# A change to a kernel

A Trainium2 kernel in raw Bass. Each change is traced through the code before it is run; then its result is given, and at the end why.

## The inputs

From the reference program:

~~~python
D_MODEL = 1024
BATCH = 1
SEQ = 256
DEPTH = 1
MLSTM_HEADS = 4
MLSTM_HEAD_DIM = D_MODEL // 8
MLSTM_WIDTH = MLSTM_HEADS * MLSTM_HEAD_DIM
HGRN_HEADS = 4
HGRN_HEAD_DIM = D_MODEL // 8
HGRN_WIDTH = HGRN_HEADS * HGRN_HEAD_DIM
MIX_WIDTH = MLSTM_WIDTH + HGRN_WIDTH
CONV_WIDTH = 4
MLSTM_CHUNK = 64
HGRN_CHUNK = 16
D_FF = ((8 * D_MODEL // 3 + 255) // 256) * 256
FFN_RESIDUAL_WEIGHT = 0.5
EPS = 1e-6
N_MOD = 9
M_NEG = -1e30
PROJ_SPLITS = [MLSTM_WIDTH, MLSTM_WIDTH, MLSTM_WIDTH, MLSTM_WIDTH, 2 * MLSTM_HEADS,
               HGRN_WIDTH, HGRN_WIDTH, HGRN_WIDTH, HGRN_WIDTH]
PROJ_WIDTH = sum(PROJ_SPLITS)
PROJ_IDX = list(np.cumsum(PROJ_SPLITS)[:-1])
CHUNK = 64
Q_BLOCK = 128
FOX_HEADS = 8
FOX_HEAD_DIM = 64
FOX_WIDTH = FOX_HEADS * FOX_HEAD_DIM
RWKV_HEADS = 8
RWKV_HEAD_DIM = 64
RWKV_WIDTH = RWKV_HEADS * RWKV_HEAD_DIM
W_LORA = 64
A_LORA = 64
G_LORA = 128
GN_EPS = 64e-5
PEER_HEADS = 8
PEER_N_KEYS = 128
PEER_N_EXPERTS = PEER_N_KEYS * PEER_N_KEYS
def setup_inputs(seed=0):
    out = dict(first_inputs(seed))
    for name, value in second_inputs(seed + 1).items():
        if name != "x":
            out[name + "_2"] = value
    return out
def setup_inputs(seed=0):
    import zlib
    import numpy as np
    out = dict(_drawn_inputs(seed))
    spreads = {}
    factors = {'ffn1_pre_g': 3.673,
     'ffn1_post_g': 4.79,
     'mix_post_g': 2.893,
     'mlstm_conv_b': 8.0,
     'mlstm_norm_g': 3.788,
     'hgrn_norm_g': 3.726,
     'ffn2_pre_g': 4.123,
     'ffn2_post_g': 5.045,
     'fox_f_bias_2': 35.128,
     'rwkv_w2_2': 8.0,
     'rwkv_k_k_2': 44.794,
     'rwkv_k_a_2': 4.348,
     'rwkv_ln_g_2': 5.377,
     'rwkv_ln_b_2': 45.225,
     'ln1_b_2': 3.945,
     'ln2_b_2': 5.685}
    for name, (base, spread) in spreads.items():
        noise = np.random.default_rng([zlib.crc32(name.encode()), seed]).standard_normal(out[name].shape)
        drawn = base * np.exp(spread * noise) if base else spread * noise
        out[name] = __import__('jax').numpy.asarray(drawn.astype(out[name].dtype))
    for name, factor in factors.items():
        out[name] = (out[name] * factor).astype(out[name].dtype)
    return out
~~~

## The kernel

This version passes the check below. Parts that the changes do not touch are left out, as marked.

~~~python
from contextlib import ExitStack
import concourse.bass as bass
import numpy as np
from concourse import mybir
ALU = mybir.AluOpType
ACT = mybir.ActivationFunctionType
F32 = mybir.dt.float32
F32R = mybir.dt.float32r
BF16 = mybir.dt.bfloat16
U32 = mybir.dt.uint32
AX_X = mybir.AxisListType.X
P = 128
S, D, F = 256, 1024, 2816
TT, KT, FT = S // P, D // P, F // P
# ... lines 15 to 30 left out
SLOTS, CHUNK = 4, 2048
# ... lines 32 to 80 left out
    return np.ascontiguousarray(np.concatenate(list(parts.values()), axis=1)), where
# ... lines 82 to 86 left out
class Banks:
    def __init__(self, banks, done, free):
        self.banks, self.done, self.free = banks, done, free
# ... lines 90 to 95 left out
    def evacuated(self, pe):
        c = self.filled
        pe.wait_ge(self.free, c.at(c.n + 4))
# ... lines 99 to 101 left out
    def get(self, eng):
        c = self.emptied
        eng.wait_ge(self.done, c.at(c.n + 1))
        c.n += 1
        return self.banks[(c.n - 1) % 4]
# ... lines 107 to 109 left out
def loop(eng, total, unroll, body, counts):
    passes = total // unroll
    if passes > 1:
        starts = [c.n for c, _ in counts]
# ... lines 114 to 125 left out
def program(nc, dram, out, where):
    ctx = ExitStack()
    with ctx:
        sems = {}
        stream = dram["stream"]
        def sem(name):
            if name not in sems:
                sems[name] = ctx.enter_context(nc.semaphore(name))
            return sems[name]
        def sb(name, shape, dt=F32):
            return ctx.enter_context(nc.sbuf_tensor(name, shape, dt))
        sizes = {"arena3": FT * S, "arena4": 6 * D, "arena5": 7 * D, "arena1": N_MOD * D, "arena2": 6 * D}
        shared = {"ring": SLOTS * CHUNK, "yT": KT * S, "yb": TT * D, "field": sum(sizes.values()), "tiny": 512}
# ... lines 139 to 146 stand in the diff
            return field[:, start:start + sizes[name]]
        arena1, arena2, arena3, arena4, arena5 = [arena(f"arena{i}") for i in range(1, 6)]
        yb = yb[:, :].rearrange("p (t d) -> p t d", t=TT)
        ring = ring_flat[:, :].rearrange("p (g n) -> p g n", g=SLOTS)
        ring_r = ring_flat_r[:, :].rearrange("p (g n) -> p g n", g=SLOTS)
        yT = yT_flat[:, :].rearrange("p (k s) -> p k s", s=S)
        y_rest, y_top = [x[:, :].rearrange("p (t k s) -> p t k s", t=TT, s=P) for x in (yT_r, yb_r)]
        n_const = max(b for _, b in where["const"].values())
# ... lines 155 to 158 left out
        n_cols = max(b for _, b in where["cols"].values())
# ... lines 160 to 166 left out
        A = Banks(banks[:4], sem("act_bank_filled"), sem("act_bank_free"))
        V = Banks(banks[4:], sem("dve_bank_filled"), sem("dve_bank_free"))
        mod = arena1[:, :].rearrange("p (m d) -> p m d", m=N_MOD)
        gains = arena2[:, :].rearrange("p (m d) -> p m d", m=6)
        hT = arena3[:, :].rearrange("p (f s) -> p f s", s=S)
        hT_r = arena3_r[:, :].rearrange("p (f s) -> p f s", s=S)
        sgate = arena4[:, 0:4 * S].rearrange("p (j s) -> p j s", j=4)
        HALF = CHUNK // 2
        def halves(*places):
            return [arena[:, at:at + HALF] for arena, at in places]
        top_slots = {
            "ffn": [halves((arena4_r, 2048), (arena4_r, 3072)), halves((arena4_r, 4096), (arena4_r, 5120)),
                    halves((arena2_r, 0), (arena2_r, 1024))],
# ... lines 180 to 185 stand in the diff
                  "mix2": ((arena2, arena2_r, 2048), halves((arena2_r, 4096), (arena4_r, 1024))),
                  "peer": ((arena5, arena5_r, 4096), top_slots["peer"][0])}
        def own_chunk(tag):
# ... lines 189 to 194 stand in the diff
        act_junk = arena4[:, 0:D]
        SH1, SC1, G1, SH2, SC2, G2, SH3, SC3, G3 = range(N_MOD)
        ident = cst("ident")
        ones_32 = tiny[:, KT * 32:KT * 32 + 32]
        turned_at = {}
        landed = [sem(f"chunk_landed{j}") for j in range(SLOTS)]
        begun = sem("chunk_begun")
        chunks = Count()
# ... lines 203 to 213 left out
        def next_chunk(pe):
            g = chunks.n
            n = 16 * (g // SLOTS + 1)
            pe.wait_ge(landed[g % SLOTS], n if chunks.term is None else chunks.term * (16 // SLOTS) + n)
            chunks.n += 1
            return ring[:, g % SLOTS, :]
        top_chunks, rest_chunks = Count(), Count()
        weights_split = sem("weights_split")
        weight_splits = {"dve": Count(), "pe": Count(), "act": Count()}
        stage_of = {}
        def split_stage(who, stage):
            stage_of[who] = (stage, weight_splits[who].n)
        def split_stage_behind_own(who, stage):
            stage_of[who] = (stage, weight_splits[who].n - 1)
        def slot_of(who):
            stage, base = stage_of[who]
            return top_slot(stage, weight_splits[who].n - 1 - base)
        def top_chunk_act(act, gap=0):
            g = top_chunks.n
            n = 16 * (g // SLOTS + 1)
            act.wait_ge(landed[g % SLOTS], n if top_chunks.term is None else top_chunks.term * (16 // SLOTS) + n)
            act.wait_ge(begun, top_chunks.at(g - gap))
            top_chunks.n += 1
# ... lines 237 to 253 stand in the diff
            pe.wait_ge(weights_split, c.at(c.n))
            chunks.n += 1
            rest = ring_r[:, g % SLOTS, :].rearrange("p (k n) -> p k n", k=k_tiles)
            tops = [x.rearrange("p (k n) -> p k n", k=k_tiles // 2) for x in slot_of("pe")]
            return [(tops[k // (k_tiles // 2)][:, k % (k_tiles // 2), :], rest[:, k, :]) for k in range(k_tiles)]
        def own_top_act(act, tag):
            whole, _, tops = own_chunk(tag)
            act.wait_ge(sem(f"own_landed_{tag}"), 16)
            for i, top in enumerate(tops):
                nc.scalar.copy(top, whole[:, i * HALF:(i + 1) * HALF]).then_inc(sem(f"own_top_{tag}"), 1)
        def own_rest_pool(pool, tag):
            whole, rest, tops = own_chunk(tag)
            for i, top in enumerate(tops):
                half = slice(i * HALF, (i + 1) * HALF)
                pool.wait_ge(sem(f"own_top_{tag}"), i + 1)
                nc.gpsimd.tensor_tensor(rest[:, half], whole[:, half], top.bitcast(F32), ALU.subtract
                                        ).then_inc(sem(f"own_split_{tag}"), 1)
        def split_dve(top, rest, x):
            v(nc.vector.tensor_copy(top, x))
            return nc.vector.tensor_tensor(rest, x, top.bitcast(F32), ALU.subtract)
        def three_passes(pe, bank, stays, moves, start, stop):
            (s_top, s_rest), (m_top, m_rest) = stays, moves
            first = pe.matmul(bank, s_top, m_top, start=start, stop=False)
            pe.matmul(bank, s_top, m_rest, start=False, stop=False)
            return first, pe.matmul(bank, s_rest, m_top, start=False, stop=stop)
# ... lines 279 to 290 left out
        bank_roots, norm_roots, halves_added = ({"dve": 0, "act": 0} for _ in range(3))
# ... lines 292 to 325 left out
        def residual_dve(dve, t, g, need, tag):
# ... lines 327 to 338 left out
            nc.vector.tensor_tensor(xh[:, t, :], xh[:, t, :], yb[:, t, :], ALU.add).then_inc(sem(f"sum_{tag}"), 1)
# ... lines 340 to 379 left out
        def residual_halves_dve(dve, t, g, need, tag):
# ... lines 381 to 384 left out
            for n in range(2):
# ... lines 386 to 388 left out
                nc.vector.scalar_tensor_tensor(yb[:, t, at], V.banks[(first + 2 * t + n) % 4][:, :],
# ... lines 390 to 392 left out
                nc.vector.tensor_tensor(xh[:, t, at], xh[:, t, at], yb[:, t, at], ALU.add).then_inc(sem(f"sum_{tag}"), 1)
        def busy_pe(pe, queue, n):
            c = queue.filled
            pe.wait_ge(queue.free, c.at(c.n + 1))
            for _ in range(n):
                pe.matmul(queue.banks[c.n % 4][:, 0:P], ident, ident, start=True, stop=True)
        IN_HALVES = ("mix", "ffn2", "mix2", "peer")
        WAITED = {"mix": (0, 16, 0), "ffn2": (0, 14, 0), "mix2": (0, 6, 5), "merged": (0, 0, 3), "peer": (0, 13, 4),
                  "mixed": (0, 0, 0)}
        def turn_pe(pe, src, tag, ready=None):
            turned_at[tag] = A.filled.n
            for t in range(TT):
                busy_pe(pe, A, WAITED[tag][t])
                for k in range(0, KT, 4):
# ... lines 407 to 414 left out
        def turn_split_act(act, tokens=range(TT)):
            for t in tokens:
                for k in range(0, KT, 4):
                    bank = A.get(act)
                    nc.scalar.copy(y_top[:, t, k:k + 4, :], bank[:, :].rearrange("p (j s) -> p j s", j=4)
                                   ).then_inc(sem("y_top_ready"), 1)
        turns = Count()
        def turn_split_dve(dve, first_bank, parts=range(2 * TT)):
            for i in parts:
                t, k = i // 2, i % 2 * 4
                turns.n += 1
                dve.wait_ge(sem("y_top_ready"), turns.n)
# ... lines 427 to 438 stand in the diff
            for c in range(0, k_tiles, 4):
                w = next_chunk(pe)[:, :].rearrange("p (k n) -> p k n", k=4)
                for t in range(TT):
                    for k in range(4):
                        ins = pe.matmul(two[t][:, :], src[:, c + k, t * P:(t + 1) * P], w[:, k, :],
                                        start=(c + k == 0), stop=(c + k == k_tiles - 1))
                        if t == 0 and k == 0:
                            ins.then_inc(begun, 1)
                    if c + k == k_tiles - 1:
                        ins.then_inc(queue.done, 1)
        def staying_pe(pe, queue, src=None):
            src = yT if src is None else src
            bank = queue.take(pe)
            w = next_chunk(pe)[:, :].rearrange("p (k n) -> p k n", k=KT)
            for j in range(2):
                for k in range(KT):
                    ins = pe.matmul(bank[:, j * S:(j + 1) * S], w[:, k, j * P:(j + 1) * P], src[:, k, :],
                                    start=(k == 0), stop=(k == KT - 1))
                    if j == 0 and k == 0:
                        ins.then_inc(begun, 1)
            ins.then_inc(queue.done, 1)
        def moving_split_pe(pe, queue):
            two = [queue.take(pe), queue.take(pe)]
            for c in range(0, KT, 4):
                w = next_split_chunk(pe, 4)
                for t in range(TT):
                    for k in range(4):
                        first, last = three_passes(pe, two[t][:, :], (y_top[:, t, c + k, :], y_rest[:, t, c + k, :]), w[k],
                                                   c + k == 0, c + k == KT - 1)
                        if t == 0 and k == 0:
                            first.then_inc(begun, 1)
                    if c + k == KT - 1:
                        last.then_inc(queue.done, 1)
        def staying_split_pe(pe, queue, begins=1):
            bank = queue.take(pe)
            w = next_split_chunk(pe, KT)
            for j in range(2):
                for k in range(KT):
                    first, last = three_passes(pe, bank[:, j * S:(j + 1) * S].rearrange("p (t s) -> p t s", t=TT),
                                               [x[:, j * P:(j + 1) * P] for x in w[k]],
                                               (y_top[:, :, k, :], y_rest[:, :, k, :]), k == 0, k == KT - 1)
                    if j == 0 and k == 0:
                        first.then_inc(begun, begins)
            last.then_inc(queue.done, 1)
        def own_split_pe(pe, queue, tag):
            turned = turned_at[tag] + 8
            _, rest, tops = own_chunk(tag)
            rest = rest.rearrange("p (k n) -> p k n", k=KT)
            tops = [x.rearrange("p (k n) -> p k n", k=KT // 2) for x in tops]
# ... lines 488 to 490 left out
            for j in range(2):
                for k in range(KT):
                    if j == 0 and k == KT // 2:
                        pe.wait_ge(A.free, turned)
                    at = slice(j * P, (j + 1) * P)
                    _, last = three_passes(pe, bank[:, j * S:(j + 1) * S].rearrange("p (t s) -> p t s", t=TT),
# ... lines 497 to 521 stand in the diff
                    if t == c // 4:
                        first.then_inc(begun, 1)
                    if c:
                        last.then_inc(V.done, 1)
        V_seen, V_end, chunk_at = {}, {}, {"ffn1": 2 * 4}
        silu_c = tiny[:, 0:KT * 32].rearrange("p (k n) -> p k n", k=KT)
# ... lines 528 to 532 left out
        def partial(tile):
            if tile < ADA_FIRST:
                return arena3[:, tile * 512:(tile + 1) * 512]
            where, at = {10: (arena3, 2048), 12: (arena2, 0), 14: (arena2, 1024), 16: (arena2, 0)}[tile - tile % 2]
            return where[:, at + tile % 2 * 512:at + tile % 2 * 512 + 512]
        def first_rows_pe(pe, bank, tile, c):
            if c == 0:
                pe.matmul(bank[0:32, :], ones_32, arena1[:, tile * 512:(tile + 1) * 512], start=True, stop=False)
            w = next_chunk(pe)[:, :].rearrange("p (k n) -> p k n", k=4)
            for k in range(4):
                ins = pe.matmul(bank[32 * k:32 * k + 32, :], silu_c[:, 4 * c + k, :], w[:, k, :],
                                start=(c == 0 and k > 0), stop=(c == 1))
                if k == 0:
                    ins.then_inc(begun, 1)
            if c == 1:
                ins.then_inc(A.done, 1)
        def first_sum_pe(pe, bank, tile, queue=A):
            pe.matmul(bank[:, :], cst("ones"), partial(tile), start=True, stop=True).then_inc(queue.done, 1)
        def first_turn_pe(pe, bank, i):
            t, k = i % 2, i // 2 * 4
            pe.wait_ge(sem("y_ffn1"), i + 1)
            for j in range(4):
                ins = pe.transpose(bank[:, j * P:(j + 1) * P], yb[:, t, (k + j) * P:(k + j + 1) * P], ident)
            ins.then_inc(V.done, 1)
        def ada_groups_pe(pe, tile, halves=(0, 1)):
            if 0 in halves:
                ada_groups_pe.bank = A.take(pe)
            bank = ada_groups_pe.bank
            for c in halves:
                w = next_chunk(pe)[:, :].rearrange("p (k n) -> p k n", k=4)
                for k in range(4):
                    ins = pe.matmul(bank[32 * k:32 * k + 32, :], silu_c[:, 4 * c + k, :], w[:, k, :],
                                    start=(c == 0), stop=(c == 1 and k > 0))
                    if k == 0:
                        ins.then_inc(begun, 1)
# ... lines 568 to 571 left out
        def ada_sum_pe(pe, tile, but=0):
# ... lines 573 to 575 left out
        def ada_groups_act(act, tile):
            bank = A.get(act)
            nc.scalar.copy(partial(tile), bank[:, :]).then_inc(A.free, 1)
# ... lines 579 to 660 left out
        def first_turn_dve(dve, i):
# ... lines 662 to 665 left out
            nc.vector.tensor_tensor(y_rest[:, t, k:k + 4, :], bank[:, :].rearrange("p (j s) -> p j s", j=4),
                                    y_top[:, t, k:k + 4, :].bitcast(F32), ALU.subtract).then_inc(V.free, 1)
# ... lines 668 to 714 left out
        def row_sum_act(act, tile):
            bank = A.get(act)
            nc.scalar.copy(row(tile), bank[:, :]).then_inc(A.free, 1)
# ... lines 718 to 723 left out
        def ffn_pe(pe, tag):
# ... lines 725 to 747 left out
            four = [V.take(pe), V.take(pe)]
            def down_part(w, g, t):
                tokens = slice(t * P, (t + 1) * P)
                for k in range(2):
                    f = 2 * g + k
                    pe.wait_ge(sem(f"hidden_{tag}"), f + 1)
                    for n in range(2):
# ... lines 755 to 757 left out
                        if k == n == 0:
                            begins = first
# ... lines 760 to 763 left out
            begins = lambda g: 1 + (FT + g - 1 in hosting)
            for g in range(FT // 2 - 2):
                w = next_split_chunk(pe, 2)
                for t in range(TT):
# ... lines 768 to 770 left out
                    if t == 0:
                        first.then_inc(begun, begins(g))
# ... lines 773 to 777 left out
            for t in range(TT):
                for i in range(2):
                    first = down_part(last_two[i], FT // 2 - 2 + i, t)
                    if t == i:
                        first.then_inc(begun, 1)
            V_end[tag] = V.filled.n
        def first_top_act(act, stage, tag, gap=0):
# ... lines 785 to 797 left out
        def ffn_act(act, tag):
# ... lines 799 to 812 left out
            if tag == "ffn1":
                for i in range(FT):
# ... lines 815 to 817 left out
                    if i == 3:
                        act.dma_start(arena2[:, D:2 * D], dram["gains"][D:2 * D].partition_broadcast(P)).then_inc(sem("gains_in"), 16)
# ... lines 820 to 936 left out
        def narrow_sum_dve(dst, bank, bias):
            parts = bank[:, 0:32].rearrange("p (t x g) -> p t x g", t=TT, x=2)
            v(nc.vector.tensor_tensor(dst, parts[:, :, 0, :], bias.unsqueeze(1).broadcast_to([P, TT, 8]), ALU.add))
            nc.vector.tensor_tensor(dst, parts[:, :, 1, :], dst, ALU.add).then_inc(V.free, 1)
# ... lines 941 to 966 left out
        def mix_pe(pe):
# ... lines 968 to 992 left out
            def values_piece(i):
# ... lines 994 to 997 left out
                for k in range(KT):
# ... lines 999 to 1002 left out
                    if (i, k) in ((0, 0), (3, 4)):
                        first.then_inc(begun, 1)
# ... lines 1005 to 1081 left out
                    ada_groups_pe(pe, LOOPED[i])
                if i - 1 in LOOPED:
                    ada_sum_pe(pe, LOOPED[i - 1], but=3)
            read_out(HEADS * TT - 1)
# ... lines 1086 to 1093 stand in the diff
            turn_split_act(act, (1,))
            top_chunk_act(act)
            late_groups_act(act, "ffn1")
            act.wait_ge(sem("conv_pad"), 1)
            for c in range(4):
                bank = A.get(act)
                nc.scalar.copy(conv_in[:, 2 * c:2 * c + 2, PAD:], bank[:, :].rearrange("p (j s) -> p j s", j=2)
                               ).then_inc(A.free, 1)
                mark(f"conv_in{c}", A.free, 4 + A.emptied.n)
                top_chunk_act(act)
# ... lines 1104 to 1108 left out
            for c in range(2):
# ... lines 1110 to 1112 left out
                top_chunk_act(act)
            top_chunk_act(act)
# ... lines 1115 to 1120 left out
            for _ in range(4):
                top_chunk_act(act)
# ... lines 1123 to 1125 left out
            top_chunk_act(act)
# ... lines 1127 to 1152 left out
            def weights_turned(h):
                bank = A.get(act)
                nc.scalar.copy(sT[:, h % 2, :], bank[:, 0:3 * P]).then_inc(A.free, 1)
            weights_turned(0)
            a(nc.scalar.activation(f_tok[:, :, :], f_tok[:, :, :], ACT.Ln))
            nc.scalar.copy(lf_top, f_tok[:, :, :]).then_inc(sem("lf_top_ready"), 1)
# ... lines 1159 to 1174 left out
            for i in range(last + 1):
                if i < last:
                    decay_exp(i + 1)
                if i % TT:
                    bank = A.get(act)
                    nc.scalar.copy(cross[:, i // TT % 2, :], bank[:, 0:P]).then_inc(A.free, 1)
# ... lines 1181 to 1192 left out
                    act.wait_ge(sem("h_squared"), last - 1)
                    head_roots(8, last - 1).then_inc(sem("h_roots"), 1)
                if i in LOOPED:
                    ada_groups_act(act, LOOPED[i])
# ... lines 1197 to 1202 stand in the diff
            for i in range(last - 1):
                h, t = divmod(i, TT)
                at = yb[:, t, W1 + h * P:W1 + (h + 1) * P]
                ins = nc.scalar.activation(at, at, ACT.Copy, scale=head_rstd[:, 8 + i:9 + i])
            ins.then_inc(sem("h_scaled"), 1)
            a(head_square(last))
            head_roots(8 + last, 1).then_inc(sem("h_root"), 1)
# ... lines 1210 to 1216 stand in the diff
            bank_root_act(act, V_end["mix"], 1, BY_HALF)
            ada_groups_act(act, 16)
            turn_split_act(act, (0,))
            norm_root_act(act, 1, sem("sum_ffn2"), 2)
            tops_behind_own_act("ffn", "ffn2")
        def mix_pool(pool):
            pool.wait_ge(sem("masks_in"), 16)
            pool.wait_ge(begun, chunk_at["mix"] + 2)
# ... lines 1225 to 1227 left out
            for t in range(TT):
                nc.gpsimd.tensor_tensor(mixg[:, t, :], mixg[:, t, :], norms[:, 0:D], ALU.mult).then_inc(sem("gains_mixed"), 1)
            pool.wait_ge(sem("gains_mixed"), 2)
            pool.wait_ge(sem("m_rstd"), 1)
            for t in range(TT):
                y, gain = [x[:, t, 0:W1].rearrange("p (h w) -> p h w", w=P) for x in (yb, mixg)]
# ... lines 1234 to 1238 left out
        def mix_dve(dve):
            vec = nc.vector
            turn_split_dve(dve, turned_at["mix"], (1, 2, 3))
            vec.memset(conv_in[:, :, 0:PAD], 0.0).then_inc(sem("conv_pad"), 1)
            narrow_split_dve(col("w_mif"), "mix")
            rest_chunk_dve(dve)
# ... lines 1245 to 1248 left out
            rest_chunk_dve(dve)
# ... lines 1250 to 1303 left out
            for what, h in M_SEQ:
                if what == "S":
# ... lines 1306 to 1314 left out
                    vec.memset(tiny[:, 500:501], 0.0).then_inc(V.free, 1)
# ... lines 1316 to 1354 left out
            def take_out(i):
                h, t = divmod(i, TT)
                at = slice(W1 + h * P, W1 + (h + 1) * P)
                if i == 0:
                    dve.wait_ge(sem("gains_mixed"), 2)
                if i < last - 1:
                    dve.wait_ge(sem("h_squared"), i + 1)
                    bank = V.get(dve)
                    vec.tensor_tensor(yb[:, t, at], bank[:, 0:P], mixg[:, t, at], ALU.mult).then_inc(V.free, 1)
# ... lines 1364 to 1368 left out
                vec.scalar_tensor_tensor(yb[:, t, at], bank[:, 0:P], rstd, mixg[:, t, at], ALU.mult, ALU.mult
                                         ).then_inc(sem("y_mixed"), 1)
                dve.wait_ge(sem("y_mixed"), i - last + 2)
                vec.memset(tiny[:, 500:501], 0.0).then_inc(V.free, 1)
            decay(0)
            for i in range(last + 1):
# ... lines 1375 to 1380 left out
                    V.through(dve)
                    dve.wait_ge(sem("h_roots"), 1)
                    vec.reciprocal(head_rstd[:, 8:8 + last - 1], head_root[:, 8:8 + last - 1]).then_inc(sem("h_rstd"), 1)
                mask(i)
# ... lines 1385 to 1390 stand in the diff
            residual_dve(dve, 0, G2, BY_HALF, "ffn2")
            ahead_dve(dve, 0, SC3, "ffn2")
            normed_dve(0, SH3, "ffn2")
            residual_dve(dve, 1, G2, BY_HALF, "ffn2")
            ahead_dve(dve, 1, SC3, "ffn2")
            turn_split_dve(dve, turned_at["ffn2"], (0,))
# ... lines 1397 to 1399 left out
        gates2 = U(arena1, 0, 4).rearrange("p (t w) -> p t w", t=TT)
        fqk = U(arena1, 4, 2).rearrange("p (c s) -> p c s", s=S)
        fv = U(arena1, 6).rearrange("p (t w) -> p t w", t=TT)
        yf, yr = C4(U(arena1, 7)), C4(U(arena1, 8))
        fdm = arena2[:, 0:FOX_H * 384].rearrange("p (h s) -> p h s", h=FOX_H)
        past_masks = const[:, where["const"]["decay"][0]:where["const"]["keep"][1]]
        fsT = past_masks[:, 0:4 * 384].rearrange("p (b s) -> p b s", b=4)
        raw = arena3[:, 0:14 * (S + 1)].rearrange("p (c s) -> p c s", c=14)
        shifted = arena4[:, 0:14 * S].rearrange("p (c s) -> p c s", s=S)
        r_c, k_c, v_c = shifted[:, 0:4], shifted[:, 4:8], shifted[:, 8:12]
        wa, gl = shifted[:, 12], shifted[:, 13]
        lora = U(arena4, 4)
        lw, cs, cb, kk, ai, bonus, g_c = [C4(U(arena5, i)) for i in range(7)]
        kap, bet, kh, rh = lw, cb, kk, r_c
        ec, tmp = C4(U(arena3, 0)), C4(U(arena3, 1))
        f8 = tiny[:, 128:144].rearrange("p (t g) -> p t g", t=TT)
        f_ax, f_e, f_l, f_lf, f_b, f_x, f_nm, f_den, f_rec = [
            tiny[:, 144 + 16 * i:160 + 16 * i].rearrange("p (t h) -> p t h", t=TT) for i in range(9)]
        f_m = tiny[:, 304:320].rearrange("p (t h) -> p t h", t=TT)
# ... lines 1419 to 1423 left out
        LC, BD = [m4(arena2, 0, P), m4(arena1, 4096, P)], [m4(arena2, 512, P), m4(arena1, 4608, P)]
        v_bd, u_bd, GT = [[blocks4(arena2, at), blocks4(arena1, at + 4096)] for at in (1024, 1536, 2048)]
        Qp, u_st = [[m4(arena2, at, DH), m4(arena1, at + 4096, DH)] for at in (2560, 2816)]
        v_st, bet_st, kh_st = [[m4(arena2, at, DH), m4(arena3, at + 1024, DH)] for at in (3072, 3328, 3584)]
# ... lines 1428 to 1463 left out
        def fox_turn_act(act, s):
            for h in (s, s + 1):
                bank = A.get(act)
                nc.scalar.copy(fsT[:, h % 4, :], bank[:, 0:3 * P]).then_inc(A.free, 1)
# ... lines 1468 to 1597 left out
        def inverse_pe(pe, g, step):
            wait_emptied(pe, f"square{g}_{step - 1}")
            wait_emptied(pe, f"u{g}" if step == 1 else f"inverse{g}_{step - 1}")
# ... lines 1601 to 1717 left out
        def erased_act(act, g):
            bank = A.get(act)
            nc.scalar.copy(X[:, :, 0:DH], quad(bank[:, 0:256]))
            nc.scalar.copy(bet_st[g % 2], quad(bank[:, 256:512])).then_inc(A.free, 1)
            mark(f"erased{g}", A.free, 4 + A.emptied.n)
        def written_act(act, g):
            bank = A.get(act)
            nc.scalar.copy(kh_st[g % 2], quad(bank[:, 0:256]))
            nc.scalar.copy(v_st[g % 2], quad(bank[:, 256:512])).then_inc(A.free, 1)
            mark(f"written{g}", A.free, 4 + A.emptied.n)
        def power_act(act, step):
            bank = A.get(act)
            n = P if step < 3 else DH
            nc.scalar.copy(powers[step % 2][:, :, 0:n], quad(bank[:, :])[:, :, 0:n]).then_inc(A.free, 1)
        def read_act(act, n):
            bank = A.get(act)
            nc.scalar.copy(yr[:, :, n * CH:(n + 1) * CH], bank[:, 0:P].rearrange("p (q s) -> p q s", q=PAIRS)).then_inc(A.free, 1)
            mark(f"y_chunks{n // (GRP // SUB)}", A.free, 4 + A.emptied.n)
        def solve_act(act, g):
            bank = A.get(act)
            nc.scalar.copy(u_st[g % 2], quad(bank[:, :])[:, :, DH:P])
            nc.scalar.copy(w_st, quad(bank[:, :])[:, :, 0:DH]).then_inc(A.free, 1)
# ... lines 1740 to 1839 left out
        def mix2_pe(pe):
# ... lines 1841 to 1888 left out
            def fox_part(i):
# ... lines 1890 to 1892 left out
                if t == 0:
                    fox_chunk.append(next_chunk(pe)[:, :].rearrange("p (k n) -> p k n", k=4))
                bank = V.take(pe)
                for k in range(4):
                    ins = pe.matmul(bank[:, :], yf[:, k, t * P:(t + 1) * P], fox_chunk[n][:, k, :], start=(k == 0), stop=(k == 3))
                    if t == k == 0:
                        ins.then_inc(begun, 1)
# ... lines 1900 to 1902 left out
            chunk_two = [next_chunk(pe)[:, :].rearrange("p (k n) -> p k n", k=4) for _ in range(2)]
            def merge_part(n, t):
                bank = V.take(pe)
                for k in range(4):
                    ins = pe.matmul(bank[:, :], yr[:, k, t * P:(t + 1) * P], chunk_two[n][:, k, :], start=(k == 0), stop=(k == 3))
                    if k == 0 and t == n:
                        ins.then_inc(begun, 1)
# ... lines 1910 to 1912 left out
            group_squares_pe(pe, last)
            merge_part(1, 0)
            busy_pe(pe, V, 8)
            pe.wait_ge(sem("rw_out"), ROUNDS)
# ... lines 1917 to 1924 stand in the diff
            top_chunk_act(act)
            act.dma_start(lora, dram["lora"]).then_inc(sem("lora_in"), 16)
            for c in range(11):
                bank = A.get(act)
                if c < 7:
                    at = (2 * c - 2) % 14
                    nc.scalar.copy(raw[:, at:at + 2, 1:], two(bank)).then_inc(A.free, 1)
                    mark(f"raw{c}", A.free, 4 + A.emptied.n)
                else:
                    nc.scalar.copy(half(fqk, c - 7), two(bank)).then_inc(A.free, 1)
                top_chunk_act(act)
# ... lines 1936 to 1952 left out
                if c == 5:
                    for i in range(2):
                        bank = A.get(act)
                        nc.scalar.copy(half(g_c, i), two(bank)).then_inc(A.free, 1)
# ... lines 1957 to 1961 left out
            def gate2_act(n):
                for t in range(TT):
                    bank = A.get(act)
                    nc.scalar.copy(gates2[:, t, n * 512:(n + 1) * 512], bank[:, :]).then_inc(A.free, 1)
            fox_exp_act(act, 0)
            top_chunk_act(act)
            fox_turn_act(act, 0)
            top_chunk_act(act)
# ... lines 1970 to 1974 left out
            top_chunk_act(act)
            gate2_act(0)
            fox_turn_act(act, 2)
            top_chunk_act(act)
            fox_exp_act(act, 4)
            top_chunk_act(act)
            gate2_act(1)
            fox_turn_act(act, 4)
            top_chunk_act(act)
            fox_exp_act(act, 6)
            top_chunk_act(act)
            gate2_act(2)
            fox_turn_act(act, 6)
            top_chunk_act(act)
            gate2_act(3)
            for n in range(2):
                for t in range(TT):
                    at = gates2[:, t, n * D:(n + 1) * D]
                    act.wait_ge(A.free, 4 + A.emptied.n)
# ... lines 1994 to 2001 stand in the diff
            tops_behind_own_act("peer", "peer")
        lns = arena2[:, 0:2 * D].rearrange("p (m d) -> p m d", m=2)
        def mix2_dve(dve):
            vec = nc.vector
            turn_split_dve(dve, turned_at["mix2"])
            vec.memset(raw[:, :, 0:1], 0.0)
            narrow_split_dve(col("w_fox"), "mix2")
            rest_chunk_dve(dve)
# ... lines 2010 to 2022 left out
            rest_chunk_dve(dve)
            rest_chunk_dve(dve)
# ... lines 2025 to 2027 left out
            for c in (2, 3, 4):
                rest_chunk_dve(dve)
                ins = shift_dve(c)
            v(ins)
            rest_chunk_dve(dve)
# ... lines 2033 to 2113 left out
            def fox_part(i):
# ... lines 2115 to 2119 left out
                vec.tensor_tensor(yb[:, t, at], gates2[:, t, at], bank[:, :], ALU.mult).then_inc(V.free, 1)
            recurrence_dve(dve, fox_part)
            last = ROUNDS - 1
            part = U(arena5, 0).rearrange("p (j n) -> p j n", j=2)
            dve.wait_ge(sem("gates_ready"), 2)
            def merge_dve(n, t):
# ... lines 2126 to 2130 left out
                return vec.tensor_tensor(yb[:, t, at], yb[:, t, at], part[:, n, :], ALU.add)
# ... lines 2132 to 2134 left out
            group_centre_dve(dve, last)
            v(merge_dve(0, 0))
            group_variance_dve(dve, last)
            group_scale_dve(dve, last)
# ... lines 2139 to 2146 stand in the diff
            dve.wait_ge(sem("lns_in"), 16)
            for t in range(TT):
                layer_sum_dve(dve, t, 1, first, BY_HALF)
                centred_dve(dve, t, lns[:, 0, :])
# ... lines 2151 to 2180 left out
        behind = arena2_r[:, 6 * D - (sum(sizes.values()) - HID):6 * D]
# ... lines 2182 to 2213 left out
        def peer_pe(pe):
# ... lines 2215 to 2223 left out
            for t in range(TT):
                for h0 in range(0, NH2, 4):
# ... lines 2226 to 2228 left out
                    for h in range(h0, h0 + 4):
                        ins = pe.matmul(bank[:, (h - h0) * P:(h - h0 + 1) * P], qT[:, h, t * P:(t + 1) * P], keys[:, h, :],
                                        start=True, stop=True)
                        if t == h == 0:
                            ins.then_inc(begun, 1)
# ... lines 2234 to 2240 left out
            mixed = Count()
# ... lines 2242 to 2252 left out
            def u_tile(tile):
# ... lines 2254 to 2259 left out
                top, rest = [x[:, slot, :].rearrange("p (k n) -> p k n", k=KT) for x in (expert_top, expert_rest)]
# ... lines 2261 to 2294 left out
            four = [V.take(pe) for _ in range(4)]
            def v_tile(g, j):
# ... lines 2297 to 2300 left out
                pe.wait_ge(v_split, mixed.at(mixed.n))
                pe.wait_ge(h_split, mixed.at(mixed.n))
# ... lines 2303 to 2335 left out
        def peer_act(act):
            turn_split_act(act)
            top_chunk_act(act)
            for c in range(8):
                bank = A.get(act)
                nc.scalar.copy(qT[:, 2 * c:2 * c + 2, :], two(bank)).then_inc(A.free, 1)
# ... lines 2342 to 2344 left out
            def top_expert():
# ... lines 2346 to 2354 left out
                nc.scalar.copy(expert_top[:, n % E_SLOTS, :], expert_w[:, n % E_SLOTS, :]).then_inc(expert_top_ready, 1)
            act.wait_ge(begun, stream.shape[0] - len(own_at))
# ... lines 2357 to 2414 left out
        def pick_dve(dve, t):
# ... lines 2416 to 2420 left out
            halves = top_s.rearrange("p (h c) k -> p h c k", c=2)
# ... lines 2422 to 2442 left out
        def peer_dve(dve):
# ... lines 2444 to 2491 left out
            mixed = Count()
            def v_rests(g, j):
                slot = mixed.n % E_SLOTS
                mixed.n += 1
                dve.wait_ge(expert_top_ready, mixed.at(NKEY - len(PLAIN) + mixed.n))
# ... lines 2497 to 2579 left out
        def _(sp):
            sp.dma_start(cols[:, :], dram["cols"]).then_inc(sem("cols_in"), 16)
            for g in range(SLOTS):
                sp.dma_start(ring[:, g, :], stream[source[g]]).then_inc(landed[g], 16)
                if g == 1:
                    sp.dma_start(const[:, 0:2 * P], dram["const"][:, 0:2 * P]).then_inc(sem("const_in"), 16)
            for g in range(SLOTS, len(source)):
                if g == 40:
                    sp.dma_start(const[:, 2 * P:], dram["const"][:, 2 * P:]).then_inc(sem("masks_in"), 16)
                sp.wait_ge(begun, g - 2)
                if g - SLOTS in row_at:
                    sp.wait_ge(sem("row_step"), 4 * (row_at.index(g - SLOTS) + 1))
                sp.dma_start(ring[:, g % SLOTS, :], stream[source[g]]).then_inc(landed[g % SLOTS], 16)
# ... lines 2593 to 2595 left out
            sp.wait_ge(begun, len(source) - 3)
            sp.dma_start(numbers, dram["numbers"].partition_broadcast(P)).then_inc(sem("numbers_in"), 16)
            for g in range(E_SLOTS):
                sp.wait_ge(begun, len(source) - 2 + g // 2)
# ... lines 2600 to 2611 left out
        def _(pe):
# ... lines 2613 to 2619 left out
        def _(act):
            act.dma_start(xh[:, :, :], dram["x"].rearrange("b (t p) d -> p (b t) d", p=P)).then_inc(sem("x_in"), 16)
            act.dma_start(arena2[:, 0:D], dram["gains"][0:D].partition_broadcast(P)).then_inc(sem("first_gain_in"), 16)
# ... lines 2623 to 2630 left out
        def _(pool):
            for i, part in enumerate((slice(0, 512 * ADA_FIRST), slice(512 * ADA_FIRST, N_MOD * D))):
                nc.gpsimd.memset(arena1[:, part], 0.0).then_inc(sem("rows_zero"), 1)
                pool.wait_ge(sem("rows_zero"), i + 1)
                pool.dma_start(arena1[0:1, part], dram["ada_b"][part].partition_broadcast(1)).then_inc(sem(f"ada_b_in{i}"), 16)
# ... lines 2636 to 2641 left out
        def _(dve):
# ... lines 2643 to 2652 left out
def layout(inputs):
# ... lines 2654 to 2665 left out
    mixed = np.stack([ffn[0][:turns], ada[8:]], 1)
# ... lines 2667 to 2705 left out
~~~

## The check

Each version is built for the chip and then run in the instruction-level simulator with its race detector on. The run must end, and the outputs must be finite and agree with the reference within bounds. A version can fail by a data race, a semaphore race, a deadlock, NaN or inf, wrong values, a read of memory that it has not written, or a refusal by the build. The simulator fills memory that was never written with NaN and refuses most reads of bytes that still belong to an earlier tile. The race detector takes semaphore waits and drains, with what follows from them, as order. Queue order serves between TensorE's matmuls and transposes, except in the row-tile case below; on another engine it does not order a compute instruction's write after an earlier compute instruction's read, whatever the distance. It also counts as data races, when nothing orders them, two engines on one PSUM bank and 32-partition quadrant, reads included; two matmuls from different row tiles of one tiling mode into one bank and quadrant; and two Pool instructions in which different Q7 cores both read or both write the same 16 partitions, the cores being counted from each operand's start partition. A wait on an engine's compute instruction covers its earlier compute instructions. Most reads of SBUF or PSUM bytes last written under another tensor's name are refused, padding included.

## Change 1, to the kernel above

~~~diff
--- before.py
+++ after.py
@@ -139,8 +139,8 @@
         with ExitStack() as names:
             rounded = {name: names.enter_context(nc.sbuf_tensor(f"{name}_rounded", [P, n], F32R))
                        for name, n in [*list(shared.items())[:3], *sizes.items(), ("tiny", 512)]}
-        ring_flat_r, yT_r, yb_r, arena2_r, arena3_r, arena4_r, arena5_r, tiny_r = [
-            rounded[name] for name in ("ring", "yT", "yb", "arena2", "arena3", "arena4", "arena5", "tiny")]
+        ring_flat_r, yT_r, yb_r, arena1_r, arena2_r, arena3_r, arena4_r, arena5_r, tiny_r = [
+            rounded[name] for name in ("ring", "yT", "yb", "arena1", "arena2", "arena3", "arena4", "arena5", "tiny")]
         ring_flat, yT_flat, yb, field, tiny = [sb(name, [P, n]) for name, n in shared.items()]
         def arena(name):
             start = sum(list(sizes.values())[:list(sizes).index(name)])
@@ -180,6 +180,10 @@
             "mix": [halves((arena5_r, 0), (arena5_r, 1024)), halves((arena5_r, 2048), (arena5_r, 3072)),
                     None, halves((arena2_r, 0), (arena2_r, 1024))],
             "mix2": [halves((arena2_r, 3072), (arena2_r, 4096)), halves((arena2_r, 5120), (arena4_r, 5120))],
+            "w_out": [halves((arena4_r, 1024), (arena4_r, 2048)), halves((arena2_r, 0), (arena2_r, 1024)),
+                      halves((arena5_r, 2048), (arena5_r, 3072)), halves((arena5_r, 4096), (arena5_r, 5120))],
+            "w_o": [halves((arena2_r, 3072), (arena2_r, 4096)), halves((arena2_r, 5120), (arena4_r, 5120)),
+                    halves((arena1_r, 4096), (arena1_r, 5120)), halves((arena1_r, 6144), (arena1_r, 7168))],
             "peer": [halves((arena3_r, 0), (arena3_r, 1024)), halves((arena3_r, 2048), (arena3_r, 3072))]}
         own_at = {"mix": ((arena2, arena2_r, 3072), halves((arena2_r, 5120), (arena5_r, 5632))),
                   "ffn2": ((arena5, arena5_r, 0), top_slots["ffn"][0]),
@@ -189,6 +193,8 @@
             (place, place_r, at), tops = own_at[tag]
             return place[:, at:at + CHUNK], place_r[:, at:at + CHUNK], tops
         def top_slot(stage, i):
+            if stage in ("w_out", "w_o"):
+                return top_slots[stage][i]
             special = {("mix", 15): 3, ("ffn", FT + FT // 2 - 1): 2}
             return top_slots[stage][special.get((stage, i), i % 2)]
         hT_top = arena5_r[:, 0:FT * S].rearrange("p (f s) -> p f s", s=S)
@@ -237,17 +243,21 @@
             weight_splits["act"].n += 1
             for half, top in enumerate(slot_of("act")):
                 nc.scalar.copy(top, ring[:, g % SLOTS, half * HALF:(half + 1) * HALF]).then_inc(sem("weight_top_ready"), 1)
-        def rest_chunk_dve(dve):
-            g, c = rest_chunks.n, weight_splits["dve"]
-            rest_chunks.n += 1
-            c.n += 1
-            for i, top in enumerate(slot_of("dve")):
+        def rest_chunk_dve(dve, parts=range(2)):
+            c = weight_splits["dve"]
+            if 0 in parts:
+                rest_chunks.n += 1
+                c.n += 1
+            g = rest_chunks.n - 1
+            for i in parts:
+                top = slot_of("dve")[i]
                 half = slice(i * HALF, (i + 1) * HALF)
                 done = 2 * c.n - 1 + i
                 dve.wait_ge(sem("weight_top_ready"), done if c.term is None else c.term * 2 + done)
                 ins = nc.vector.tensor_tensor(ring_r[:, g % SLOTS, half], ring[:, g % SLOTS, half],
                                               top.bitcast(F32), ALU.subtract)
-            ins.then_inc(weights_split, 1)
+            if 1 in parts:
+                ins.then_inc(weights_split, 1)
         def next_split_chunk(pe, k_tiles):
             g, c = chunks.n, weight_splits["pe"]
             c.n += 1
@@ -427,12 +437,6 @@
                 bank = A.banks[(first_bank + i) % 4]
                 nc.vector.tensor_tensor(y_rest[:, t, k:k + 4, :], bank[:, :].rearrange("p (j s) -> p j s", j=4),
                                         y_top[:, t, k:k + 4, :].bitcast(F32), ALU.subtract).then_inc(A.free, 1)
-        def turn_act(act):
-            for t in range(TT):
-                for k in range(0, KT, 4):
-                    bank = A.get(act)
-                    nc.scalar.copy(yT[:, k:k + 4, t * P:(t + 1) * P],
-                                   bank[:, :].rearrange("p (j s) -> p j s", j=4)).then_inc(A.free, 1)
         def moving_pe(pe, queue, k_tiles=KT, src=None):
             src = yT if src is None else src
             two = [queue.take(pe), queue.take(pe)]
@@ -497,25 +501,27 @@
                                            (tops[k // 4][:, k % 4, at], rest[:, k, at]),
                                            (y_top[:, :, k, :], y_rest[:, :, k, :]), k == 0, k == KT - 1)
             last.then_inc(queue.done, 1)
-        def output_pe(pe):
+        def output_pe(pe, stage, tag):
+            chunk_at[stage] = chunks.n
+            split_stage("pe", stage)
             four = [V.take(pe) for _ in range(4)]
             def part(w, n, t, c):
                 for k in range(4):
-                    ins = pe.matmul(four[2 * t + n][:, :], yT[:, c + k, t * P:(t + 1) * P], w[:, k, :],
-                                    start=(c + k == 0), stop=(c + k == KT - 1))
+                    first, last = three_passes(pe, four[2 * t + n][:, :], (y_top[:, t, c + k, :], y_rest[:, t, c + k, :]), w[k],
+                                               c + k == 0, c + k == KT - 1)
                     if k == 0:
-                        first = ins
-                return first, ins
-            chunk = lambda: next_chunk(pe)[:, :].rearrange("p (k n) -> p k n", k=4)
+                        begins = first
+                return begins, last
             for c in (0, 4):
-                w = chunk()
+                w = next_split_chunk(pe, 4)
                 for t in range(TT):
+                    pe.wait_ge(A.free, turned_at[tag] + 4 + 2 * t + c // 4 + 1)
                     first, last = part(w, 0, t, c)
                     if t == 0:
                         first.then_inc(begun, 1)
                     if c:
                         last.then_inc(V.done, 1)
-            w = [chunk(), chunk()]
+            w = [next_split_chunk(pe, 4), next_split_chunk(pe, 4)]
             for t in range(TT):
                 for c in (0, 4):
                     first, last = part(w[c // 4], 1, t, c)
@@ -1086,8 +1092,7 @@
             pe.wait_ge(sem("m_normed"), 1)
             pe.wait_ge(sem("h_scaled"), 1)
             turn_pe(pe, yb, "mixed")
-            A.evacuated(pe)
-            output_pe(pe)
+            output_pe(pe, "w_out", "mixed")
             V_end["mix"] = V.filled.n
             ada_groups_pe(pe, BEHIND["mix"][0])
         def mix_act(act):
@@ -1197,6 +1202,11 @@
                 if i - 1 in LOOPED:
                     ada_sum_act(act, LOOPED[i - 1])
                     mark("looped_rows", A.free, 4 + A.emptied.n)
+                if i == last - 1:
+                    act.wait_ge(sem("gains_mixed"), 2)
+                    split_stage("act", "w_out")
+                    top_chunks.n = chunk_at["w_out"]
+                    top_chunk_act(act, 4)
             a(head_square(last - 1))
             head_roots(8 + last - 1, 1).then_inc(sem("h_root"), 1)
             act.wait_ge(sem("h_rstd"), 1)
@@ -1210,7 +1220,9 @@
             act.wait_ge(V.free, 4 + quad_at[last])
             act.dma_start(arena2[:, 3 * D:6 * D], dram["gains"][3 * D:6 * D].partition_broadcast(P)
                           ).then_inc(sem("late_gains_in"), 16)
-            turn_act(act)
+            turn_split_act(act)
+            for i in range(1, 4):
+                top_chunk_act(act, max(i - 1, 0))
             own_top_act(act, "ffn2")
             bank_root_act(act, V_end["mix"], 0, BY_HALF)
             norm_root_act(act, 0, sem("sum_ffn2"), 1)
@@ -1385,6 +1397,12 @@
                 if i:
                     take_out(i - 1)
             take_out(last)
+            split_stage("dve", "w_out")
+            rest_chunks.n = chunk_at["w_out"]
+            rest_chunk_dve(dve)
+            turn_split_dve(dve, turned_at["mixed"])
+            for _ in range(3):
+                rest_chunk_dve(dve)
             late_gate_dve(dve, G2, 1.0, 3, "ffn1")
             await_mark(dve, "looped_rows")
             v(nc.vector.scalar_tensor_tensor(mod[:, SC3, :], mod[:, SC3, :], 1.0, gains[:, 4, :], ALU.add, ALU.mult))
@@ -1917,8 +1935,7 @@
             for n in range(2):
                 merge_part(n, 1)
             turn_pe(pe, yb, "merged")
-            A.evacuated(pe)
-            output_pe(pe)
+            output_pe(pe, "w_o", "merged")
             V_end["mix2"] = V.filled.n
         def mix2_act(act):
             turn_split_act(act)
@@ -1994,8 +2011,13 @@
                     ins = nc.scalar.activation(at, at, ACT.Sigmoid)
                 ins.then_inc(sem("gates_ready"), 1)
             recurrence_act(act)
+            split_stage("act", "w_o")
+            top_chunks.n = chunk_at["w_o"]
+            top_chunk_act(act, 4)
             group_root_act(act, ROUNDS - 1)
-            turn_act(act)
+            turn_split_act(act)
+            for _ in range(3):
+                top_chunk_act(act, 4)
             act.dma_start(arena2[:, 0:2 * D], dram["lns"][0:2 * D].partition_broadcast(P)).then_inc(sem("lns_in"), 16)
             own_top_act(act, "peer")
             layer_norm_act(act, [(t, n) for n in range(2) for t in range(TT)])
@@ -2139,8 +2161,15 @@
             group_affine_dve(dve, last)
             group_gate_dve(dve, last)
             merge_dve(1, 0).then_inc(sem("y_merged"), 1)
+            split_stage("dve", "w_o")
+            rest_chunks.n = chunk_at["w_o"]
+            rest_chunk_dve(dve, (0,))
             v(merge_dve(0, 1))
+            rest_chunk_dve(dve, (1,))
             merge_dve(1, 1).then_inc(sem("y_merged"), 1)
+            turn_split_dve(dve, turned_at["merged"])
+            for _ in range(3):
+                rest_chunk_dve(dve)
             first = V_end["mix2"] - 4
             for t in range(TT):
                 layer_sum_dve(dve, t, 0, first, BY_HALF)
~~~

### Trace

1. The hunks in order.
- `arena1_r` names arena1 under the rounded type.
- `top_slots` gains `w_out` (arena4_r 1024–3072; arena2_r 0–2048; arena5_r 2048–4096; arena5_r 4096–6144) and `w_o` (arena2_r 3072–5120; arena2_r 5120–6144 with arena4_r 5120–6144; arena1_r 4096–6144; arena1_r 6144–8192).
- `top_slot` indexes these four directly.
- `rest_chunk_dve` can do one half at a time; `weights_split` is raised with half 1.
- `turn_act` goes away.
- `output_pe` uses `next_split_chunk`, `three_passes`, y_top/y_rest, and waits on `A.free`.
- `mix_pe` and `mix2_pe` lose `A.evacuated(pe)`.
- `mix_act` splits w_out chunk 0 at `i == last - 1`, turns with `turn_split_act`, then splits chunks 1 to 3.
- `mix_dve` adds four rests and the turn.
- `mix2_act` and `mix2_dve` do the same for w_o.

2. Counts. Let B = `chunk_at["w_out"]`. PE calls `next_split_chunk` four times, ACT calls `top_chunk_act` 1 + 3 times, and DVE calls `rest_chunk_dve` 1 + 3 times. Each `weight_splits` count rises by 4, and stage bases are taken before the first call, so indices run 0, 1, 2, 3. For w_o, DVE calls (0,), (1,) and then three whole ones: `c.n` rises once for the first pair, `g = rest_chunks.n - 1` is the same slot in both, and waits are `2*c.n-1` and `2*c.n`. PE waits for one `weights_split` per chunk. These agree.

3. Does the turn lose an order when `A.evacuated` goes? `part` (c, t) needs turned piece i = 2t + c/4, and PE waits `turned_at[tag] + 4 + 2 * t + c // 4 + 1`. At c=0 this gives +5 for t=0 and +7 for t=1; at c=4, +6 and +8. `turn_split_dve` raises `A.free` once per piece in order 0, 1, 2, 3, and piece i reads y_top after `y_top_ready`. The free count starts at 4, as the `4 + A.emptied.n` marks show. Hence every y_top and y_rest read has its writer waited for.

4. y_top lies in yb. Does ACT overwrite a transpose source? Piece (t, k) is columns 1024t + 128k to +512, the very columns that its four transposes read, and ACT first takes the bank by `A.done`. Pool, ACT and DVE writers of yb come before the turn through `m_normed`, `h_scaled` and the mixed waits. In `w_out`, `residual_dve` rewrites yb[t] only once both halves of the norm exist, so token t's matmuls are over. The corresponding body of `layer_sum_dve` is left out.

5. Can the early split stall? Chunk B lands after `sp.wait_ge(begun, g - 2)`, that is begun ≥ B-2, and ACT itself asks for begun ≥ B-4. The table `LOOPED` is left out. For B+1 to B+3 the SP waits are B-1, B and B+1. ACT's three calls use gaps 0, 1 and 2, so each waits for begun ≥ B+1. PE raises B+1 at its first matmul of chunk B, which needs DVE's rest of B and turned piece 0; ACT has supplied both tops by then. PE needs chunk B+1 only afterwards. No cycle appears in these lines.

6. What does begun ≥ B+1 prove? It proves that PE has run the first matmul of chunk B, and that DVE got past `take_out(last)`, because DVE's rest of B follows it. So slots 1 to 3, in arena2 and arena5, replace material used before then. That part is sound as far as printed.

7. What follows on ACT is `own_top_act(act, "ffn2")`. `own_at["ffn2"]` has tops `top_slots["ffn"][0]`, which are arena4_r 2048–3072 and 3072–4096. Slot 0 of `w_out` is `halves((arena4_r, 1024), (arena4_r, 2048))`. The columns 2048–3072 of arena4 are in both.

8. Who reads those columns? For k_tiles 4, `tops[k // 2]` sends k = 2 and 3 to the half at 2048. PE reads it in `part(w, 0, 0, 0)` at k = 2, 3 and again in `part(w, 0, 1, 0)`. `first` is the k=0 matmul of t=0, so B+1 precedes all these reads. Completion of chunk B's reads is first signalled by begun = B+2, from the c=4 trip, or by the first `V.done`.

9. Does ACT wait for either before `nc.scalar.copy(top, whole[...])`? After the turn ACT waits for `landed` of B+1, B+2 and B+3. The last DMA was issued after begun ≥ B+1 only, so it proves nothing more. `begun` is waited at B+1 three times. `bank_root_act`, which takes the V banks, comes after `own_top_act`. The remaining wait is `own_landed_ffn2` ≥ 16. The line that issues that DMA is left out; only if it were issued after begun ≥ B+2 would it order the copy. None of the printed lines does so. The six intervening copies take time, but time is no order for the detector.

10. Could DVE's read of the same top be the hazard? DVE subtracts chunk B before `weights_split`, PE waits on that, and ACT waits on begun B+1. That side is ordered; only PE's remains.

11. Second block. `own_at["peer"]` tops are in arena3 at 0–2048, and w_o uses arena2, arena4 and arena1, so no such overlap. The w_o slots at arena1 4096–8192 cover fqk, fv, yf and the odd-group buffers that lie in arena1. They are written after `turn_split_act`, whose `A.done` follows PE's fox and recurrence matmuls, and `y_merged` covers DVE. Slot 0 at arena2 3072 covers `v_st[0]`, `bet_st[0]` and `kh_st[0]`, and is written after ACT emptied the last read. Other uses are left out.

12. Operands are legal: ACT writes and PE reads the tops under the rounded names, and DVE reads a bitcast of them. Afterwards `ada_groups_act(act, 16)` writes arena2 0–512 behind `bank_root_act(..., 1, BY_HALF)`, hence after the last token's output matmuls.

13. Weighing: counts, turn order and the second block hold in print. The one exposed place is arena4 columns 2048–3072, where ACT's ffn2 top copy may overtake PE's reads of w_out chunk 0. Unless the left-out DMA of the own chunk waits for begun B+2 or later, a data race is to be expected first.

Verdict before the run: it fails with a data race (chance of passing: 42 in 100).

### Result

The version failed with a data race.

~~~text
RaceCondition: Single-core race (core 0)
WRITE(arena4_rounded) without proper synchronization with prior op READ(arena4_rounded) which is PE instruction #2321, but this WRITE is only synchronized with PE instructions through #2301.
Prior Instruction I-3120 :  PE Matmult out=[dt.float32@bank4_set:[[512, 128], [1, 512]]] in=[dt.float32r@arena4_rounded_set+2048:[[6144, 128], [1, 512]], dt.float32r@yT_rounded_set+1280:[[2048, 128], [1, 128]]] start_tensor_calc=False stop_tensor_calc=False tile_size=(128, 128) tile_position=(0, 0) 
Current Instruction I-11157 : ACT TensorCopy wait:S[own_landed_ffn2]>=16 out=[dt.float32r@arena4_rounded_set+2048:[[6144, 128], [1, 1024]]] in=[dt.float32@field_set+11776:[[34304, 128], [1, 1024]]]  update:S[own_top_ffn2]++1
~~~

## Trying a fix

Steps 7 to 9 found it. PE #2321 is the third pass at t=1, k=2 of w_out chunk B; #2301, 20 earlier, is its first matmul, begun B+1. Gap 2 for `i` = 3 proves no more. `own_top_act` needs B+2; the last split can supply it.

~~~diff
--- before.py
+++ after.py
@@ -1223,5 +1223,5 @@
             turn_split_act(act)
             for i in range(1, 4):
-                top_chunk_act(act, max(i - 1, 0))
+                top_chunk_act(act, min(i - 1, 1))
             own_top_act(act, "ffn2")
             bank_root_act(act, V_end["mix"], 0, BY_HALF)
~~~

The waits become B+1, B+1 and B+2. PE raises B+2 at the c=4, t=0 matmul, after both tokens' reads of chunk B, so the ffn2 top copy is ordered. That matmul needs only chunk B+1 and turned piece 1, whose tops ACT has already supplied, so no cycle arises. No count or space changes. The remaining risk is a second race over the other new slots, whose neighbours are partly in left-out lines. Chance of passing: 75 in 100.

The patched version passed the check.

The run confirms that `begun` ≥ B+2 orders the `ffn2` top copy; the patched version was not run on a chip. It cures the fault. It gives up some overlap: chunk B+3's top copy can no longer run beside PE's chunk B matmuls. A wait just before `own_top_act(act, "ffn2")` would keep that. The forecast's "needs only chunk B+1 and turned piece 1" is false: in PE's queue that matmul also follows t=1's wait for piece 2, at c=0.

## Why change 1 failed

A wait covers PE only up to the instruction that raised the semaphore; that rule comes from the message and the check's description. The passing kernel made the same copy, but its `output_pe` read plain ring chunks and no arena4 top, so nothing needed this order.

The engines run in parallel on a chip too, and the Trainium skill's overview calls unsynchronised access a real hazard. Whether the timing on a chip would expose this race was not tested.

The trace in hindsight. Steps 7 to 9 decided it, and they hold. Step 9 left open whether the unseen DMA behind `own_landed_ffn2` waits for B+2; the message shows that this wait gives no such order. Steps 4, 11 and 12 leaned partly on bodies left out, among them `residual_dve`, `bank_root_act` and `recurrence_act`. The patched version, which alters only one ACT wait here, settles those doubts for the simulator alone. It asks no less of `begun` than the failing one at any split, and it ran to its end, so it also answers step 5's doubt about a stall there. The trace named no second fault.

To carry over. When a new temporary buffer is laid over columns that later code on another engine already overwrites, check that the overwrite waits for a signal behind the last new read. A "begun" count raised by the chunk's first matmul does not cover the rest of that chunk.
